# A change to a kernel

A Trainium2 kernel in raw Bass. Each change is traced through the code before it is run; then its result is given, and at the end why.

## The inputs

From the reference program:

~~~python
D_MODEL = 1024
BATCH = 1
SEQ = 256
DEPTH = 2
CHUNK = 64
Q_BLOCK = 128
MEM_LEN = 256
BRANCH_W = D_MODEL // 2
HEAD_DIM = 64
D_RNN = BRANCH_W
RNN_BLOCKS = 8
RNN_BLOCK_W = D_RNN // RNN_BLOCKS
CONV_W = 4
RG_C = 8.0
DSA_HEADS = BRANCH_W // HEAD_DIM
DSA_LATENT = 128
IDX_HEADS = 8
IDX_DIM = 64
TOPK_MAX = 256
FOX_HEADS = BRANCH_W // HEAD_DIM
MEM_HEADS = 4
MEM_HEAD_DIM = 128
NUM_BUCKETS = 32
MAX_DISTANCE = 128
D_FF = 2816
N_BRANCH = 3
EPS = 1e-6
NEG = -1e30
IN_SPLITS = (D_RNN, D_RNN,
             DSA_HEADS * HEAD_DIM, DSA_LATENT, IDX_HEADS * IDX_DIM, IDX_DIM, IDX_HEADS,
             FOX_HEADS * HEAD_DIM, FOX_HEADS * HEAD_DIM, FOX_HEADS * HEAD_DIM, FOX_HEADS,
             D_MODEL, D_MODEL, D_MODEL)
D_IN = sum(IN_SPLITS)
kernel_name = 'hybrid_chunk_causal_rglru_dsa_fox_block'
~~~

The reference program's inputs, by name, type and shape:

~~~text
x: float32 [1, 256, 1024]
mem: float32 [1, 256, 1024]
ffn1_norm: float32 [2, 1024]
ffn1_w_gu: float32 [2, 1024, 5632]
ffn1_w_down: float32 [2, 2816, 1024]
mix_norm: float32 [2, 1024]
w_in: float32 [2, 1024, 6864]
conv_w: float32 [2, 4, 512]
conv_b: float32 [2, 512]
rg_wa: float32 [2, 8, 64, 64]
rg_ba: float32 [2, 512]
rg_wx: float32 [2, 8, 64, 64]
rg_bx: float32 [2, 512]
rg_lambda: float32 [2, 512]
kv_norm: float32 [2, 128]
w_uk: float32 [2, 8, 64, 128]
w_uv: float32 [2, 8, 128, 64]
forget_bias: float32 [2, 8]
w_branch: float32 [2, 3, 512, 1024]
w_out: float32 [2, 1024, 1024]
xattn_norm: float32 [2, 1024]
mem_norm: float32 [2, 1024]
w_mq: float32 [2, 1024, 512]
w_mkv: float32 [2, 1024, 1024]
w_mo: float32 [2, 512, 1024]
ffn2_norm: float32 [2, 1024]
ffn2_w_gu: float32 [2, 1024, 5632]
ffn2_w_down: float32 [2, 2816, 1024]
t5_bias: float32 [32, 8]
final_norm: float32 [1024]
~~~

## The kernel

This version passes the check below. Parts that the changes do not touch are left out, as marked.

~~~python
from contextlib import ExitStack
import numpy as np
import concourse.bass as bass
from concourse import mybir
F32 = mybir.dt.float32
F32R = mybir.dt.float32r
ACT = mybir.ActivationFunctionType
ALU = mybir.AluOpType
AX_X = mybir.AxisListType.X
P = 128
SEQ = 256
D = 1024
KT = D // P
TT = SEQ // P
DEPTH = 2
# ... lines 16 to 19 left out
BT = BW // P
# ... lines 21 to 23 left out
BLOCKS = ((0, 0), (1, 0), (0, 1), (1, 1))
LAST_BLOCKS = ((0, 0), (0, 1), (1, 0), (1, 1))
# ... lines 26 to 30 left out
CONV_W = 4
# ... lines 32 to 36 left out
UC = 2048
HALF = UC // 2
RING = 3
MISC = 208
# ... lines 41 to 49 left out
SUMS_OF = (4, 4, 2, 4, 4, 4)
SSQ = sum(SUMS_OF)
# ... lines 52 to 66 left out
def qk_slots(s):
    if s % 2 == 0:
        return (0,) if s == 0 else ()
    return tuple(k for k in (s, s + 1) if k < STREAM)
def pv_pair(s):
    return (s - 3) // 2 if s % 2 and 3 <= s < STREAM + 3 else None
FFN_ORDER = [("tile", 0)]
for _i in range(PAIRS - 2):
    FFN_ORDER += [("tile", 2 * _i + 1), ("tile", 2 * _i + 2), ("down", _i)]
FFN_ORDER += [("tile", FT - 3), ("tile", FT - 2), ("tile", FT - 1), ("down", PAIRS - 2), ("down", PAIRS - 1)]
FFN_LOOP = PAIRS - 4
UP_LOADS = [sum(FFN_ORDER[e][0] == "tile" for e in range(c, RING * PAIRS, RING)) for c in range(RING)]
assert len(FFN_ORDER) == RING * PAIRS
class Plan:
    def __init__(self):
        self.units, self.jobs, self.bank, self.use = {}, {}, {}, {}
        self.uses = [0, 0, 0, 0]
        self.job_of = {}
        self.sum_no = {}
        self.last_sums = []
        self.turn = 0
        for st, n in (("ffn1", 0), ("ffn2", 3)):
            if st == "ffn2":
                self.mix()
            self.norm(n)
            for at, (kind, no) in enumerate(FFN_ORDER):
                self.units[(st, at)] = len(self.units)
                if kind == "tile":
                    for g in range(2):
                        self.job((st, no, g), 2 * (no % 2) + g)
                    self.job_of[(st, at)] = (st, no, 1)
                else:
                    self.sum((st, at), at == len(FFN_ORDER) - 1)
        assert len(self.units) % RING == 0
        self.sums = len(self.sum_no)
    def job(self, name, bank=None):
        if bank is None:
            bank = self.turn = (self.turn + 1) % 4
        self.jobs[name] = len(self.jobs)
        self.bank[name], self.use[name] = bank, self.uses[bank]
        self.uses[bank] += 1
    def acc_job(self, name):
        self.jobs[name] = len(self.jobs)
    def unit(self, name):
# ... lines 111 to 119 left out
    def w_unit(self, name):
        self.unit(name)
        if name[0] == "b":
            self.job((name, 0))
            self.job((name, 1))
            self.job_of[name] = (name, 1)
        else:
            self.job(name)
            self.job_of[name] = name
    def mix(self):
        self.norm(1, (0, 1))
        self.job("chan")
        self.job("ukT")
        self.norm(1, (2, 3))
        self.w_unit("xr0")
        self.job("row")
# ... lines 136 to 189 left out
PLAN = Plan()
# ... lines 191 to 207 left out
def block_kernel(nc, t, out):
    ctx = ExitStack()
    with ctx:
# ... lines 211 to 230 left out
        xr = at("xr", [P, BT, SEQ + CONV_W])
        gr = at("gr", [P, BT, SEQ])
# ... lines 233 to 244 left out
        act_hi, act_lo = act[:, 0, :, :], act[:, 1, :, :]
# ... lines 246 to 248 left out
        raw_hi, raw_lo = raw_act[:, 0, :, :], raw_act[:, 1, :, :]
# ... lines 250 to 258 left out
        qi = at("qi", [P, BT, SEQ])
        t5_score = at("t5_score", [P, 2, 2, SEQ], over="qc")
        vc = at("vc", [P, TT, BW])
        ki = at("ki", [P, SEQ])
        nat = at("nat", [P, TT, MISC], over="qc")
# ... lines 264 to 267 left out
        pt = at("pt", [P, 2, 2, 2, P])
# ... lines 269 to 289 left out
        ident = at("ident", [P, P])
        diag = at("diag", [P, TT, P])
        ones = at("ones", [P, P])
# ... lines 293 to 303 left out
        rstd = at("rstd", [P, TT])
        scaled_rstd = at("scaled_rstd", [P, TT])
# ... lines 306 to 315 left out
        work = ctx.enter_context(nc.psum_tensor("work", [P, 4, 512], F32))
# ... lines 317 to 320 left out
        def sem(name):
            return ctx.enter_context(nc.semaphore(name))
# ... lines 323 to 329 left out
        job_done = sem("job_done")
# ... lines 331 to 333 left out
        gains_landed = sem("gains_landed")
        first_gains_landed = sem("first_gains_landed")
        first_landed = [sem(f"first_landed{part}") for part in range(2)]
# ... lines 337 to 343 stand in the diff
        nt_scaled = sem("nt_scaled")
        cross_ready = sem("cross_ready")
        row_done = sem("row_done")
# ... lines 347 to 396 left out
        def wait_done(eng, l, name):
            eng.wait_ge(job_done, l * JOBS + PLAN.jobs[name] + 1)
        def wait_free(eng, l, name):
            b = PLAN.bank[name]
            eng.wait_ge(bank_free[b], l * PLAN.uses[b] + PLAN.use[name] + 1)
# ... lines 402 to 406 left out
        def wait_jobs(eng, l, evacuated, free=None):
# ... lines 408 to 416 left out
        def ps(name):
            return work[:, PLAN.bank[name], :]
# ... lines 419 to 428 left out
            return ps(("pv", j))[:, 0:2 * P].rearrange("p (a t) -> p a t", a=2)
# ... lines 430 to 433 left out
        def split_hi(eng, l, u, part, left, misc=False, up=None):
            slot, turn, u0 = u
            if part == 0:
                if up is not None:
                    eng.wait_ge(up_landed[slot], (l * (2 * UP_LOADS[slot]) + up + (slot != 0)) * 16)
                eng.wait_ge(landed[slot], (l * ROUNDS + turn + (slot != 0)) * 16)
# ... lines 440 to 442 left out
            kind = "misc" if misc else None
            eng.activation(halves(w_hi, slot, kind, part), halves(raw, slot, kind, part), ACT.Copy)\
               .then_inc(hi_ready, 1)
        def split_lo(eng, l, u, part, left=None, misc=False, up=None):
            slot, turn, u0 = u
            eng.wait_ge(hi_ready, l * (2 * UNITS) + u0 * 2 + part + 1)
            kind = "misc" if misc else None
            eng.tensor_tensor(halves(w_lo, slot, kind, part), halves(raw, slot, kind, part),
                              halves(w_hi, slot, kind, part).bitcast(F32), ALU.subtract).then_inc(lo_ready, 1)
# ... lines 452 to 463 left out
        def ffn_unit(st, at, i=0):
            base = PLAN.units[(st, 0)]
            return at % RING, i + (base + at) // RING, i * RING + (base + at)
        def up_of(st, at, i=0):
# ... lines 468 to 471 left out
        def wait_tile(eng, l, st, no, i=0):
            eng.wait_ge(job_done, l * JOBS + i * 4 + (PLAN.jobs[(st, no, 1)] + 1))
        def wait_tile_bank(eng, l, st, no, g, more, i=0):
# ... lines 475 to 478 left out
        def splits(eng, split, l, name, parts=(0, 1)):
            u = PLAN.units[name] + RING
            misc = u == PLAN.units["misc"]
            first = PLAN.units[("ffn2", 0)]
# ... lines 483 to 487 left out
        def _(sp):
            def load(l, u, src, dst=None):
                slot, turn, u0 = u
# ... lines 491 to 496 left out
            def ffn(l, st, w_gu, w_down):
                gu = w_gu[bass.ds(l, 1)].rearrange("o (k p) (g n) -> p (o k) g n", p=P, g=2)
                dn = w_down[bass.ds(l, 1)].rearrange("o (f p) n -> p (o f) n", p=P)
                def step(at, i=0):
                    u = ffn_unit(st, at, i)
                    kind, no = FFN_ORDER[at]
# ... lines 503 to 541 left out
            for l in range(DEPTH):
# ... lines 543 to 581 left out
                ffn(l, "ffn2", t["ffn2_w_gu"], t["ffn2_w_down"])
            sp.wait_ge(x_ready, 16 * (DEPTH - 1) + 16)
# ... lines 584 to 592 left out
        def _(g):
            g.memset(ident[:], 0.0)
# ... lines 595 to 597 left out
            g.memset(ones[:], 1.0)
# ... lines 599 to 601 left out
            g.affine_select(out=ident[:], in_=ident[:], compare_op=ALU.not_equal, fill=1.0, base=0,
                            pattern=[[-1, P]], channel_multiplier=1)
            g.affine_select(out=causal[:, P:SEQ], in_=causal[:, P:SEQ], compare_op=ALU.is_ge, fill=NEG, base=0,
                            pattern=[[-1, P]], channel_multiplier=1)
# ... lines 606 to 612 stand in the diff
                    g.tensor_scalar(ms[:, tt:tt + 1], ssq[:, tt, 0:1], ssq[:, tt, 1:2], EPS, ALU.add, ALU.add)
                else:
# ... lines 615 to 626 stand in the diff
                g.tensor_tensor(heads, heads, causal[:, P:SEQ].unsqueeze(1).to_broadcast([P, 2, P]), ALU.subtract)\
                 .then_inc(causal_ready, 1)
            def bias_and_score(l, s):
# ... lines 630 to 639 left out
            for tt in range(TT):
                power(0, 0, tt)
            g.wait_ge(consts_landed, 32)
            for first, n, b in bucket_runs():
                g.tensor_copy(brow[:, first:first + n], tab[:, b:b + 1].to_broadcast([HEADS, n]))
            g.memset(brow[:, SEQ - 1 + P:SEQ + P], 0.0)
            g.drain()
            g.wait_ge(job_done, PLAN.jobs[("ffn1", 2 * T5_PAIR, 1)] + 1)
# ... lines 648 to 654 left out
                            bass.AP(tensor=rows_dram, offset=SEQ - 1 - P - ROWS * a,
                                    ap=[[SEQ + P - 1, ROWS], [ROWS * (SEQ + P), HEADS], [1, SEQ]]))\
                 .then_inc(t5_landed, 16)
# ... lines 658 to 664 stand in the diff
                        causal_bias(0)
                    g.wait_ge(ri_ready, l * STREAM + s + 1)
                    s_len = P * ((s % 8) // 4 + 1)
                    g.tensor_tensor(lg[:, s % 2, :, 0:s_len], lg[:, s % 2, :, 0:s_len],
                                    ri[:, s % 2, :].unsqueeze(2).to_broadcast([P, 2, s_len]), ALU.mult)\
                     .then_inc(p_ready, 1)
                    if 0 < s < 4:
                        causal_bias(s)
                    if 8 <= s + 1 < STREAM:
# ... lines 674 to 683 stand in the diff
                for b in blocks:
                    tt, nh = b // 2, b % 2
                    order = BLOCKS if l < DEPTH else LAST_BLOCKS
                    a.wait_ge(x_ready, l * 16 + (4 * st + order.index((tt, nh)) + 1))
                    a.activation(junk[:, b, :], x[:, tt, nh * 512:nh * 512 + 512], ACT.Square,
                                 scale=D ** -0.5, accum_out=ssq[:, tt, nh:nh + 1]).then_inc(ssq_ready, 1)
            def norm_hi(l, n, k, dst, name):
                if k % 2 == 0:
                    wait_done(a, l, name)
                a.activation(dst[:, k, :], ps2(name)[:, k % 2, :], ACT.Copy, scale=gain[:, n, k:k + 1])\
                 .then_inc(act_hi_ready, 1)
            def norm_his(l, n, tiles=range(KT), dst=act_hi):
# ... lines 696 to 698 left out
            def rows_of_x(l, st, dst=act_hi):
                norm_his(l, st, range(4), dst)
                squares(l, st, (0, 1))
                norm_his(l, st, range(4, KT), dst)
                squares(l, st, (2, 3))
            def copy_out(l, name, dst, src=None, scale=1.0):
                wait_done(a, l, name)
                a.activation(dst, ps2(name) if src is None else src, ACT.Copy, scale=scale).then_inc(bank_of(name), 1)
            def ffn(l, st):
                def gated(no, i=0):
                    c = no % 2
                    wait_tile(a, l, st, no, i)
                    for g in range(2):
                        a.activation(gu_s[:, c, g, :], work[:, 2 * c + g, SEQ:2 * SEQ], ACT.Copy).then_inc(cross_ready, 1)
# ... lines 713 to 716 left out
                def h_high(no, i=0, dst=h_hi):
                    c = no % 2
                    a.wait_ge(h_f_ready, l * (2 * FT) + i * 2 + (tile_no(st, no) + 1))
                    a.activation(dst[:, c, :], h_f[:, c, :], ACT.Copy).then_inc(h_hi_ready, 1)
                def nxt(at, part, i=0):
                    kind, no = FFN_ORDER[at]
                    def left():
                        if kind == "tile":
# ... lines 725 to 736 left out
                def triple(n, i=0):
                    at = 1 + RING * n
                    tile(at, i)
                    tile(at + 1, i, False)
                    wait_sum(a, l, (st, at + 2), i + 1)
# ... lines 742 to 747 stand in the diff
                nxt(0, 0)
                silu(0)
                nxt(0, 1)
# ... lines 751 to 764 left out
                gated(FT - 1)
                silu(FT - 1)
                h_high(FT - 1, dst=last_hi)
# ... lines 768 to 773 stand in the diff
                    if j >= 2:
                        wait_evac(a, l, ("b" + kind[1] + "0", j % 2))
                    elif kind != "ga":
                        wait_evac(a, l, ("ba1" if kind == "gc" else "bc1", j % 2))
                    wait_done(a, l, name)
                    a.activation(gate[:, j % 2, :, :], ps2(name), ACT.Tanh, scale=0.5).then_inc(bank_of(name), 1)
                elif kind in ("qb", "qc", "kc"):
                    dst = {"qb": qb, "qc": qc, "kc": kc}[kind]
                    copy_out(l, name, dst[:, 2 * j:2 * j + 2, :])
                elif kind == "vc":
                    copy_out(l, name, vc[:, :, 256 * j:256 * j + 256])
                elif kind == "mk":
                    copy_out(l, name, mem_k[:, 2 * j:2 * j + 2, :])
            def first_split(l, c):
                def left():
                    if c == 0:
                        a.wait_ge(bank_free[3], l * PLAN.uses[3] + 1)
                    elif c == 1 and l:
                        wait_sum(a, l - 1, ("ffn2", RING * PAIRS - 2), 1)
# ... lines 793 to 796 left out
            def first_split_half(part):
                a.wait_ge(first_landed[part], 32)
                a.activation(halves(w_hi, 0, None, part), halves(raw, 0, None, part), ACT.Copy).then_inc(hi_ready, 1)
# ... lines 800 to 805 left out
            a.activation(soft[:, 0:1], minus_half[:, 0:1], ACT.Copy)
            for l in range(DEPTH):
# ... lines 808 to 817 left out
                rows_of_x(l, 1, raw_hi)
                splits(a, split_hi, l, ("ffn1", RING * PAIRS - 1))
                wait_done(a, l, "chan")
                a.activation(ch[:, 5:7, :].rearrange("p n m -> p (n m)"), ps("chan")[:, 5 * BT:7 * BT], ACT.Copy, scale=0.5)
# ... lines 822 to 830 stand in the diff
                        a.wait_ge(nt_scaled, l * 4 + kk // 2 + 1)
                    a.activation(act_hi[:, kk, :], ps2(("nt", 1, kk // 2))[:, kk % 2, :], ACT.Copy,
                                 scale=gain[:, 1, kk:kk + 1]).then_inc(act_hi_ready, 1)
                for j in range(2):
                    splits(a, split_hi, l, f"xr{j}")
                for j in range(2):
                    wait_done(a, l, f"gr{j}")
                    a.activation(gr[:, 2 * j:2 * j + 2, :], ps2(f"gr{j}"), ACT.Gelu_apprx_tanh)\
                     .then_inc(bank_of(f"gr{j}"), 1)
                    splits(a, split_hi, l, f"gr{j}")
                def rg_gates(m):
                    wait_done(a, l, ("rg", m))
                    a.activation(rg_r[:, m, :], ps2(("rg", m))[:, 0, :], ACT.Tanh, scale=0.5, bias=ch[:, 5, m:m + 1])
                    a.activation(rg_i[:, m, :], ps2(("rg", m))[:, 1, :], ACT.Tanh, scale=0.5, bias=ch[:, 6, m:m + 1])\
                     .then_inc(bank_of(("rg", m)), 1)
                wait_done(a, l, "nat")
                a.activation(nat[:], ps("nat")[:, 0:TT * MISC].rearrange("p (a n) -> p a n", a=TT), ACT.Copy)\
                 .then_inc(bank_of("nat"), 1)
                a.drain()
                for tt in range(TT):
                    a.activation(c_nat[:, tt, :], nat[:, tt, HD + HEADS:F_AT], ACT.Square,
# ... lines 852 to 863 left out
                wait_done(a, l, "ki")
                a.activation(ki[0:HD, :], ps("ki")[0:HD, 0:SEQ], ACT.Copy)
                a.activation(ki[HD:P, :], ps("ki")[0:HD, 0:SEQ], ACT.Copy).then_inc(bank_of("ki"), 1)
# ... lines 867 to 878 left out
                copy_out(l, "cT", c_t[:], ps("cT")[:, 0:SEQ])
# ... lines 880 to 885 left out
                for i in range(IDX_SLOTS):
                    blk, h, base, m = idx_slot_of(i)
                    s_len = P * (blk + 1)
                    wait_done(a, l, ("dots", i))
                    if i >= 2:
                        a.wait_ge(score_step, l * 8 + (i - 1))
                    a.activation(lg[:, i % 2, :, 0:s_len], ps2(("dots", i))[:, :, 0:s_len], ACT.Relu)\
                     .then_inc(bank_of(("dots", i)), 1)
                    if i == 2:
                        a.wait_ge(rg_v, l + 1)
                        a.activation(rg_r[:], xr[:, :, 0:SEQ], ACT.Sqrt, scale=-1.0).then_inc(rg_sqrt, 1)
                    if i == 6:
                        a.wait_ge(rg_h, l * 2 + 2)
                        a.activation(o_hi[0][:], gr[:], ACT.Copy).then_inc(oa_ready, 1)
# ... lines 900 to 902 left out
                for s in range(STREAM + 3):
                    if pv_pair(s) is not None:
                        j = pv_pair(s)
                        blk, pr = slot_of(2 * j)
                        wait_done(a, l, ("pv", j))
# ... lines 908 to 913 left out
                                 ps(("pt", k))[:, 0:2 * n_s * P].rearrange("p (h c t) -> p h c t", h=2, t=P))
# ... lines 915 to 927 left out
                            copy_out(l, ("vb", tt), v_b[:, tt, :], ps(("vb", tt)))
                    if s == 8:
                        a.dma_start(mem_x[:], t["mem"][0].rearrange("(a p) d -> p a d", p=P)).then_inc(mem_landed, 16)
                    if s == 10:
                        a.wait_ge(mem_landed, l * 16 + 16)
                        for b in range(2 * TT):
                            a.activation(mem_junk[:, b, :], mem_x[:, b // 2, (b % 2) * 512:(b % 2) * 512 + 512], ACT.Square,
                                         scale=D ** -0.5, accum_out=ssq[:, b // 2, b % 2:b % 2 + 1]).then_inc(ssq_ready, 1)
                    if s == 11:
                        a.wait_ge(rstd_ready, l * 12 + 8)
# ... lines 938 to 961 left out
                def mem_exp(s):
                    a.wait_ge(mmax_ready, l * MEM_SLOTS + s + 1)
                    if s >= 2:
                        wait_done(a, l, ("mpt", s - 2))
                    for j in range(2):
                        e = a.activation(lg[:, s % 2, j, :], mem_logits(s)[:, j, :], ACT.Exp,
                                         scale=scaled_rstd[:, s % 2:s % 2 + 1],
# ... lines 969 to 980 left out
                                 ps(("mpt", s)).rearrange("p (h c t) -> p h c t", h=2, t=P))
# ... lines 982 to 985 left out
                for s in range(MEM_SLOTS):
                    wait_done(a, l, ("mpv", s))
                    a.activation(o_hi[0][:, 2 * (s // 2):2 * (s // 2) + 2, (s % 2) * P:(s % 2) * P + P],
                                 ps(("mpv", s))[:, 0:2 * P].rearrange("p (h t) -> p h t", h=2), ACT.Copy)\
# ... lines 990 to 999 left out
            for tt in range(TT):
                if tt == 1:
                    squares(DEPTH, 0, (3,))
                a.wait_ge(rstd_ready, DEPTH * 12 + tt + 1)
# ... lines 1004 to 1007 left out
        def _(v):
            def norm_lo(l, n, k, hi, lo, name, order):
                if k % 2 == 0:
                    v.wait_ge(act_hi_ready, l * 48 + (order * 8 + k + 2))
# ... lines 1012 to 1018 left out
            def residual(l, st, scale=None, blocks=range(2 * TT)):
                for b in blocks:
# ... lines 1021 to 1023 left out
                    v.scalar_tensor_tensor(out=x[:, tt, cols], in0=acc[:, tt, cols],
                                           scalar=scaled_rstd[:, tt:tt + 1] if scale is None else scale,
                                           in1=x[:, tt, cols], op0=ALU.mult, op1=ALU.add).then_inc(x_ready, 1)
# ... lines 1027 to 1037 left out
            def ffn(l, st):
# ... lines 1039 to 1044 left out
                def scaled(no, i=0):
                    c = no % 2
                    v.drain()
                    if no == 0:
                        v.wait_ge(row_ready, 2 * l + (st == "ffn2") + 1)
                    v.tensor_tensor(gu_s[:, c, 0, :], gu_s[:, c, 0, :], rstd_row[:], ALU.mult).then_inc(gate_ready, 1)
                def product(no, i=0):
# ... lines 1052 to 1054 left out
                    v.tensor_tensor(h_f[:, c, :], h_s[:, c, :], gu_s[:, c, 1, :], ALU.mult).then_inc(h_f_ready, 1)
# ... lines 1056 to 1097 left out
            def filler(l, name):
                kind, j = name[:2], int(name[2])
                if kind[0] == "b":
                    for half in range(2):
# ... lines 1102 to 1104 left out
                        if kind == "ba":
                            wait_evac(v, l, f"ga{2 * j + half}")
                            v.scalar_tensor_tensor(out=m2, in0=g2, scalar=1.0, in1=ps2((name, half)), op0=ALU.add,
                                                   op1=ALU.mult).then_inc(bank_of((name, half)), 1)
                            continue
                        wait_evac(v, l, f"g{kind[1]}{2 * j + half}")
# ... lines 1111 to 1123 left out
            for l in range(DEPTH):
# ... lines 1125 to 1144 left out
                def scaled_xr(j):
                    wait_done(v, l, f"xr{j}")
                    v.tensor_tensor(xr[:, 2 * j:2 * j + 2, CONV_W - 1:CONV_W - 1 + SEQ], ps2(f"xr{j}"),
                                    rstd_row[:].unsqueeze(1).to_broadcast([P, 2, SEQ]), ALU.mult)\
                     .then_inc(bank_of(f"xr{j}"), 1)
                wait_evac(v, l, "row")
# ... lines 1151 to 1169 left out
                wait_evac(v, l, "chan")
# ... lines 1171 to 1182 left out
                wait_done(v, l, "fT")
                v.tensor_scalar(f_z[:], ps("fT")[0:HEADS, 0:SEQ], fb[:, bass.ds(l, 1)], None, ALU.add)\
                 .then_inc(bank_of("fT"), 1)
                v.drain().then_inc(fz_ready, 1)
                wait_evac(v, l, "nat")
                v.tensor_scalar(wi[:], nat[:, :, HD:HD + HEADS], HEADS ** -0.5, HD ** -0.5, ALU.mult, ALU.mult)
                v.wait_ge(params_landed, l * 192 + 192)
                for tt in range(TT):
                    v.wait_ge(rstd_ready, l * 12 + 5 + tt)
                    v.scalar_tensor_tensor(out=c_nat[:, tt, :], in0=nat[:, tt, HD + HEADS:F_AT], scalar=rstd[:, tt:tt + 1],
                                           in1=kvg[:], op0=ALU.mult,
                                           op1=ALU.mult).then_inc(c_ready, 1)
# ... lines 1195 to 1207 left out
                wait_evac(v, l, ("rg", BT - 1))
# ... lines 1209 to 1216 left out
                v.scalar_tensor_tensor(out=xr[:, :, 0:SEQ], in0=xr[:, :, 0:SEQ], scalar=1.0, in1=rg_r[:],
                                       op0=ALU.add, op1=ALU.mult).then_inc(rg_v, 1)
                splits(v, split_lo, l, "qi1")
                def index_scores(i):
# ... lines 1221 to 1223 left out
                    wait_evac(v, l, ("dots", i))
# ... lines 1225 to 1250 left out
                for s in range(STREAM + 3):
                    if s < STREAM:
# ... lines 1253 to 1258 left out
                        if s < 8:
                            if blk == 1:
                                v.wait_ge(causal_ready, l * 4 + s - 3)
                            v.scalar_tensor_tensor(out=lgs, in0=logits(s), scalar=-HD ** -0.5,
                                                   in1=fox_bias[:, 2 * pr:2 * pr + 2, 0:s_len], op0=ALU.mult,
# ... lines 1264 to 1268 left out
                        else:
                            v.wait_ge(t5_score_ready, l * 8 + s - 7)
                            v.scalar_tensor_tensor(out=lgs, in0=logits(s), scalar=-HD ** -0.5,
                                                   in1=t5_score[:, s % 2, :, 0:s_len], op0=ALU.mult, op1=ALU.subtract)
# ... lines 1273 to 1281 left out
                    if pv_pair(s) is not None:
                        j = pv_pair(s)
                        blk, pr = slot_of(2 * j)
                        v.wait_ge(o_part, l * O_PARTS + j + 1)
                        dst = (slice(0, P), slice(pr, pr + 2), slice(blk * P, blk * P + P))
# ... lines 1287 to 1293 stand in the diff
                    if s < 8:
                        sc = score[:, s // 4, 0:P * (s // 4 + 1)]
                        for _ in range(2):
                            v.max(top8[:], sc)
# ... lines 1298 to 1300 left out
                        if s % 4 == 3:
                            v.tensor_scalar(sc, sc, 0.5 * TAKEN, NEG, ALU.is_gt, ALU.mult).then_inc(score_ready, 1)
                    if 13 <= s < 17:
                        for k in (2 * (s - 13), 2 * (s - 13) + 1):
                            norm_lo(l, 4, k, mem_hi, mem_lo, ("mt", k // 2), 3)
                    filler(l, FILL[s])
                splits(v, split_lo, l, FILL[STREAM + 2])
                for name in AFTER:
                    filler(l, name)
                    if name[:2] == "bb":
                        for j in (2 * int(name[2]), 2 * int(name[2]) + 1):
                            v.wait_ge(mrg_hi_ready, l * 4 + j + 1)
                            v.scalar_tensor_tensor(out=mrg_lo[:, 2 * j:2 * j + 2, :], in0=merged[:, 2 * j:2 * j + 2, :],
                                                   scalar=0.5, in1=mrg_hi[:, 2 * j:2 * j + 2, :].bitcast(F32), op0=ALU.mult,
# ... lines 1315 to 1331 left out
                for s in range(MEM_SLOTS):
# ... lines 1333 to 1335 left out
                    if s < TT:
                        v.wait_ge(rstd_ready, l * 12 + 9 + s)
# ... lines 1338 to 1345 left out
                for s in range(MEM_SLOTS):
                    v.wait_ge(o_part, l * O_PARTS + STREAM // 2 + s + 1)
                    dst = (slice(0, P), slice(2 * (s // 2), 2 * (s // 2) + 2), slice((s % 2) * P, (s % 2) * P + P))
                    v.tensor_tensor(o_lo[0][dst], ps(("mpv", s))[:, 0:2 * P].rearrange("p (h t) -> p h t", h=2),
                                    o_hi[0][dst].bitcast(F32), ALU.subtract).then_inc(bank_of(("mpv", s)), 1)
# ... lines 1351 to 1365 left out
                else:
                    def final_scale(tt):
                        v.drain()
                        v.wait_ge(rstd_ready, DEPTH * 12 + tt + 1)
                        v.tensor_scalar(final_out[:, tt, 512:D], final_out[:, tt, 512:D], rstd[:, tt:tt + 1], None,
                                        ALU.mult).then_inc(out_ready[1], 1)
# ... lines 1372 to 1376 left out
        def _(pe):
            def ready(l, u, part=1):
                slot, turn, u0 = u
                pe.wait_ge(lo_ready, l * (2 * UNITS) + u0 * 2 + (part + 1 + 2 * RING))
            def transposed(l, n, k, tt):
                mm = pe.transpose(ps2(("nt", n, k // 2))[:, k % 2, tt * P:tt * P + P],
                                  x[:, tt, k * P:(k + 1) * P], ident[:])
                if tt == TT - 1 and k % 2:
                    mm.then_inc(job_done, 1)
# ... lines 1386 to 1394 left out
            def late_transposes(l, n, meanwhile=None):
# ... lines 1396 to 1401 left out
                for k in (4, 5):
                    transposed(l, n, k, 1)
                for k in (6, 7):
# ... lines 1405 to 1411 stand in the diff
            def hi_split(l, u, part):
                pe.wait_ge(hi_ready, l * (2 * UNITS) + u[2] * 2 + part + 1)
            def products(kn, late=False):
                half = kn // 2
                if late:
                    first = [(n, k) for ks in (range(half), range(half, kn)) for n in (0, 1) for k in ks]
                    return first + [(2, k) for k in range(kn)]
                return [(n, k) for n in range(3) for k in range(kn)]
            def operands_ready(l, u, n, k, kn, order=None):
                if k % (kn // 2) == 0 and n < 2:
                    (hi_split, ready)[n](l, u, k // (kn // 2))
                if order is not None and k % 2 == 0:
                    if n == 0:
# ... lines 1425 to 1437 stand in the diff
                        first = k * (UC // kn) + col + m * P
                        mm = pe.matmul(ps2(job)[:, m, :], ww[:, slot, first:first + P], xx[:, k, :],
                                       start=(n == 0 and k == 0 and m == 0), stop=(n == 2 and k == kn - 1),
                                       skip_group_check=True)
                mm.then_inc(job_done, 1)
            def rows(l, u, out_ps, cols, x_hi, x_lo):
                slot = u[0]
                xw = ((x_hi, w_hi), (x_hi, w_lo), (x_lo, w_hi))
                for n, k in products(KT):
                    operands_ready(l, u, n, k, KT)
                    xx, ww = xw[n]
                    for tt in range(TT):
                        mm = pe.matmul(out_ps(tt), xx[:, k, tt * P:tt * P + P],
                                       ww[:, slot, k * 256 + cols[0]:k * 256 + cols[1]],
                                       start=(n == 0 and k == 0 and tt == 0), stop=(n == 2 and k == KT - 1),
                                       skip_group_check=True)
                return mm
            def v_unit(l, name, x_hi, x_lo):
                wait_free(pe, l, name)
                rows(l, unit(name), lambda tt: ps2(name)[:, tt, :], (0, 256), x_hi, x_lo).then_inc(job_done, 1)
            def sum_unit(l, u, a_hi, a_lo, k0, first, last, kk_wait=None, norm=None, blocks=BLOCKS):
                slot = u[0]
                def group(kk, tt, nh):
                    for n, (xx, ww) in enumerate(((a_hi, w_hi), (a_hi, w_lo), (a_lo, w_hi))):
                        mm = pe.matmul(acc[:, tt, nh * 512:nh * 512 + 512], xx[:, k0 + kk, tt * P:tt * P + P],
                                       ww[:, slot, kk * D + nh * 512:kk * D + nh * 512 + 512],
                                       start=(first and kk == 0 and n == 0), stop=(last and kk == 1 and n == 2),
# ... lines 1465 to 1487 left out
            def ffn(l, st, n):
                def gate_up(at, i=0, middle=None):
# ... lines 1490 to 1494 left out
                    for k in range(KT):
# ... lines 1496 to 1505 left out
                        for g in range(2):
# ... lines 1507 to 1509 left out
                            if k == KT - 1:
                                mm.then_inc(job_done, 1)
# ... lines 1512 to 1521 left out
                pe.wait_ge(row_ready, 2 * l + (st == "ffn2") + 1)
# ... lines 1523 to 1539 left out
            def filler(l, name):
                kind, j = name[:2], int(name[2])
# ... lines 1542 to 1552 left out
                    two_tiles(l, name, x_hi=mem_hi, x_lo=mem_lo, needs=[("mt", i) for i in range(4)])
# ... lines 1554 to 1567 left out
            pe.transpose(work[:, 3, 0:16], gains_in[0:16, :], ident[0:16, 0:16]).then_inc(setup_pe, 1)
            for l in range(DEPTH):
# ... lines 1570 to 1573 left out
                if l == 0:
                    pe.wait_ge(gain_ready, 1)
                    pe.wait_ge(gains_landed, 4 * 16)
                    pe.transpose(work[:, 3, 0:80], gains_in[:], ident[0:80, 0:80]).then_inc(setup_pe, 1)
                    keep_busy(16)
                ffn(l, "ffn1", 0)
                def params():
                    wait_free(pe, l, "chan")
                    pe.wait_ge(params_landed, l * 192 + 192)
                    pe.matmul(ps("chan")[:, 0:8 * BT], chan_in[:], ident[0:8 * BT, 0:8 * BT], start=True, stop=True)\
                      .then_inc(job_done, 1)
                    wait_free(pe, l, "ukT")
                    for m in range(BT):
                        mm = pe.transpose(ps("ukT")[:, m * P:m * P + P], w_uk[:, m, :], ident[:])
                    mm.then_inc(job_done, 1)
                late_transposes(l, 1, params)
                def rg_gates(m):
                    wait_free(pe, l, ("rg", m))
                    for n, w in enumerate((wa, wx)):
# ... lines 1593 to 1604 stand in the diff
                wait_free(pe, l, "nat")
                rows(l, u, lambda tt: ps("nat")[:, tt * MISC:tt * MISC + MISC], (0, MISC), act_hi, act_lo)\
                    .then_inc(job_done, 1)
# ... lines 1608 to 1610 left out
                wait_jobs(pe, l, ["nat"], "fT")
                for tt in range(TT):
                    mm = pe.transpose(ps("fT")[0:HEADS, tt * P:tt * P + P], nat[:, tt, F_AT:MISC], ident[:])
                mm.then_inc(job_done, 1)
                wait_free(pe, l, "ki")
                for tt in range(TT):
                    mm = pe.transpose(ps("ki")[0:HD, tt * P:tt * P + P], nat[:, tt, 0:HD], ident[:])
                mm.then_inc(job_done, 1)
                two_tiles(l, "qi0")
# ... lines 1620 to 1622 left out
                wait_free(pe, l, "cT")
                for tt in range(TT):
                    mm = pe.transpose(ps("cT")[:, tt * P:tt * P + P], c_nat[:, tt, :], ident[:])
                mm.then_inc(job_done, 1)
                two_tiles(l, "qi1")
                for i in range(IDX_SLOTS):
                    blk, h, base, m = idx_slot_of(i)
                    s_len = P * (blk + 1)
                    wait_jobs(pe, l, ["ki", f"qi{m // 2}"], ("dots", i))
# ... lines 1632 to 1634 left out
                    mm.then_inc(job_done, 1)
                    if i in IDX_FILL:
                        filler(l, IDX_FILL[i])
                for s in range(STREAM + 3):
                    for k in qk_slots(s):
# ... lines 1640 to 1642 left out
                        wait_jobs(pe, l, [f"qc{pr // 2}", f"kc{pr // 2}"] if k < 8 else [f"qb{pr // 2}", ("kb", pr // 2)])
# ... lines 1644 to 1648 left out
                        mm.then_inc(job_done, 1)
                    if pv_pair(s) is not None:
                        n = pv_pair(s)
                        for k in (2 * n, 2 * n + 1):
                            blk, pr = slot_of(k)
                            values = vc if k < 8 else v_b
                            wait_jobs(pe, l, [("pt", k)] + (["vc0", "vc1"] if k < 8 else [("vb", 0), ("vb", 1)]), ("pv", n))
# ... lines 1656 to 1660 left out
                        mm.then_inc(job_done, 1)
                    if 0 <= s - 1 < STREAM:
# ... lines 1663 to 1665 left out
                        wait_free(pe, l, ("pt", k))
                        for j in range(2):
                            for c in range(n_s):
                                col = (j * n_s + c) * P
                                mm = pe.transpose(ps(("pt", k))[:, col:col + P], lg[:, k % 2, j, c * P:c * P + P], ident[:])
                        mm.then_inc(job_done, 1)
                    if s in (2, 3):
                        wait_jobs(pe, l, ["ukT", "cT"], ("kb", s - 2))
# ... lines 1674 to 1676 left out
                        mm.then_inc(job_done, 1)
                    if s == 8:
                        for tt in range(TT):
                            wait_jobs(pe, l, ["cT"], ("vb", tt))
                            pe.matmul(ps(("vb", tt)), c_t[:, tt * P:tt * P + P], w_uv[:].rearrange("p h d -> p (h d)"),
                                      start=True, stop=True).then_inc(job_done, 1)
                    if 13 <= s < 17:
                        pe.wait_ge(mem_scaled, (l + 1) * TT)
                        wait_free(pe, l, ("mt", s - 13))
# ... lines 1686 to 1689 left out
                        mm.then_inc(job_done, 1)
# ... lines 1691 to 1700 left out
                for s in range(MEM_SLOTS):
                    wait_jobs(pe, l, [f"mk{s // 2}", f"mq{s // 2}"])
# ... lines 1703 to 1706 left out
                    mm.then_inc(job_done, 1)
                for j in range(2):
                    v_unit(l, f"mv{j}", mem_hi, mem_lo)
                    for s in (2 * j, 2 * j + 1):
                        pe.wait_ge(mp_ready, l * MEM_SLOTS + s + 1)
                        wait_free(pe, l, ("mpt", s))
                        for h in range(2):
                            for c in range(2):
                                mm = pe.transpose(ps(("mpt", s))[:, (2 * h + c) * P:(2 * h + c + 1) * P],
                                                  lg[:, s % 2, h, c * P:c * P + P], ident[:])
                        mm.then_inc(job_done, 1)
                for s in range(MEM_SLOTS):
                    wait_jobs(pe, l, [("mpt", s), f"mv{s // 2}"], ("mpv", s))
# ... lines 1720 to 1722 left out
                            mm = pe.matmul(ps(("mpv", s))[:, j * P:j * P + P], mem_v[:, c, h * P:h * P + P],
                                           mem_pt[s // 2][:, s % 2, j, c, :], start=(c == 0), stop=(c == 1))
                    mm.then_inc(job_done, 1)
                for j in range(2):
                    sum_unit(l, unit(f"mo{j}"), o_hi[0], o_lo[0], 2 * j, j == 0, j == 1,
                             lambda kk, j=j: wait_jobs(pe, l, [("mpv", 2 * j), ("mpv", 2 * j + 1)]), (l, 3))
# ... lines 1729 to 1747 left out
~~~

## The check

Each version is built for the chip and then run in the instruction-level simulator with its race detector on. The run must end, and the outputs must be finite and agree with the reference within bounds. A version can fail by a data race, a semaphore race, a deadlock, NaN or inf, wrong values, a read of memory that it has not written, or a refusal by the build. The simulator fills memory that was never written with NaN and refuses most reads of bytes that still belong to an earlier tile. The race detector takes semaphore waits and drains, with what follows from them, as order. Queue order serves between TensorE's matmuls and transposes, except in the row-tile case below; on another engine it does not order a compute instruction's write after an earlier compute instruction's read, whatever the distance. It also counts as data races, when nothing orders them, two engines on one PSUM bank and 32-partition quadrant, reads included; two matmuls from different row tiles of one tiling mode into one bank and quadrant; and two Pool instructions in which different Q7 cores both read or both write the same 16 partitions, the cores being counted from each operand's start partition. A wait on an engine's compute instruction covers its earlier compute instructions. Most reads of SBUF or PSUM bytes last written under another tensor's name are refused, padding included.

## Change 1, to the kernel above

~~~diff
--- before.py
+++ after.py
@@ -337,7 +337,7 @@
         consts_landed = sem("consts_landed")
         params_landed = sem("params_landed")
         ssq_ready = sem("ssq_ready")
-        mix_diag = sem("mix_diag")
+        diag_ready = sem("diag_ready")
         rstd_ready = sem("rstd_ready")
         act_hi_ready = sem("act_hi_ready")
         nt_evacuated = sem("nt_evacuated")
@@ -606,7 +606,7 @@
             g.affine_select(out=chunked[:, P + CHUNK:SEQ], in_=chunked[:, P + CHUNK:SEQ], compare_op=ALU.is_ge,
                             fill=NEG, base=-CHUNK, pattern=[[0, CHUNK]], channel_multiplier=1)
             g.drain().then_inc(consts_ready, 1)
-            def power(l, n, tt, diagonal=True):
+            def power(l, n, tt):
                 step = (SUMS_OF + SUMS_OF[:1])[n] // TT
                 g.wait_ge(ssq_ready, l * SSQ + (sum(SUMS_OF[:n]) + step * (tt + 1)))
                 if step == 2:
@@ -615,12 +615,9 @@
                     g.tensor_scalar(ms[:, tt:tt + 1], ssq[:, tt, 0:1], 1.0 / LAT, EPS, ALU.mult, ALU.add)
                 g.drain()
                 e = g.tensor_tensor(rstd[:, tt:tt + 1], ms[:, tt:tt + 1], minus_half[:, 0:1], ALU.pow)
-                if diagonal:
+                if n == 4:
                     g.drain()
-                    e = g.tensor_scalar(diag[:, tt, :], ident[:], rstd[:, tt:tt + 1], None, ALU.mult)
-                    if n in (0, 4, 5, 6):
-                        e = g.tensor_scalar(scaled_rstd[:, tt:tt + 1], rstd[:, tt:tt + 1],
-                                            float(P) ** -0.5 if n == 4 else 0.5, None, ALU.mult)
+                    e = g.tensor_scalar(scaled_rstd[:, tt:tt + 1], rstd[:, tt:tt + 1], float(P) ** -0.5, None, ALU.mult)
                 e.then_inc(rstd_ready, 1)
             def causal_bias(pr):
                 heads = fox_bias[:, 2 * pr:2 * pr + 2, P:SEQ]
@@ -658,7 +655,7 @@
             for l in range(DEPTH):
                 for n in (1, 2):
                     for tt in range(TT):
-                        power(l, n, tt, False)
+                        power(l, n, tt)
                 for s in range(STREAM):
                     if s == 0:
                         g.wait_ge(bias_landed, l * 32 + 32)
@@ -674,10 +671,10 @@
                         bias_and_score(l, s + 1)
                     if s == 10:
                         for tt in range(TT):
-                            power(l, 3, tt, False)
+                            power(l, 3, tt)
                 for n in range(4, len(SUMS_OF) + 1):
                     for tt in range(TT):
-                        power(l, n, tt, l + 1 < DEPTH or n < len(SUMS_OF))
+                        power(l, n, tt)
         @block.scalar
         def _(a):
             def squares(l, st, blocks=range(2 * TT)):
@@ -742,6 +739,7 @@
                     h_high(2 * n + 2, i)
                     for part in range(2):
                         nxt(at + 2, part, i)
+                diagonals(l, 10 if st == "ffn2" else 0, True)
                 gated(0)
                 a.wait_ge(row_done, 2 * l + (st == "ffn2") + 1)
                 a.activation(rstd_row[:], acc2(0)[:, 0, :], ACT.Copy).then_inc(row_ready, 1)
@@ -768,6 +766,12 @@
                 if st == "ffn1":
                     splits(a, split_hi, l, (st, at + 2))
                     splits(a, split_hi, l, (st, at + 3))
+            def diagonals(l, first, scaled=False):
+                for tt in range(TT):
+                    a.wait_ge(rstd_ready, l * 12 + first + tt + 1)
+                    a.activation(diag[:, tt, :], ident[:], ACT.Copy, scale=rstd[:, tt:tt + 1]).then_inc(diag_ready, 1)
+                    if scaled:
+                        a.activation(scaled_rstd[:, tt:tt + 1], rstd[:, tt:tt + 1], ACT.Copy, scale=0.5)
             def filler(l, name):
                 kind, j = name[:2], int(name[2])
                 if kind[0] == "g" and kind != "gr":
@@ -822,9 +826,7 @@
                 a.activation(ch[:, 0:5, :].rearrange("p n m -> p (n m)"), ps("chan")[:, 0:5 * BT], ACT.Copy)
                 a.activation(ch[:, 7, :], ps("chan")[:, 7 * BT:8 * BT], ACT.Copy).then_inc(bank_of("chan"), 1)
                 copy_out(l, "ukT", w_uk[:], ps("ukT").rearrange("p (m c) -> p m c", m=BT))
-                for tt in range(TT):
-                    a.wait_ge(rstd_ready, l * 12 + 3 + tt)
-                    a.activation(diag[:, tt, :], ident[:], ACT.Copy, scale=rstd[:, tt:tt + 1]).then_inc(mix_diag, 1)
+                diagonals(l, 2)
                 copy_out(l, "row", rstd_row[:], ps("row")[:, 0:SEQ])
                 for kk in range(KT):
                     if kk % 2 == 0:
@@ -1287,7 +1289,7 @@
                         v.tensor_tensor(o_lo[j < 4][dst], pv_ps(j), o_hi[j < 4][dst].bitcast(F32),
                                         ALU.subtract).then_inc(bank_of(("pv", j)), 1)
                     splits(v, split_lo, l, ahead, (1,))
-                    if s == 0:
+                    if s == 4:
                         v.wait_ge(oa_ready, l * 1 + 1)
                         v.tensor_tensor(o_lo[0][:], gr[:], o_hi[0][:].bitcast(F32), ALU.subtract)
                         v.drain().then_inc(oa_lo_ready, 1)
@@ -1405,7 +1407,7 @@
                     for tt in range(TT):
                         transposed(l, n, k, tt)
             def rstd_rows(l, st):
-                pe.wait_ge(rstd_ready, l * 12 + (12 if st == "ffn2" else 2))
+                pe.wait_ge(diag_ready, l * (3 * TT) + (6 if st == "ffn2" else 2))
                 for tt in range(TT):
                     mm = pe.matmul(acc2(0)[:, 0, tt * P:tt * P + P], ones[:], diag[:, tt, :], start=True, stop=True)
                 mm.then_inc(row_done, 1)
@@ -1425,13 +1427,15 @@
                         pe.wait_ge(act_hi_ready, l * 48 + ORDER_OF[order] * 8 + k + 2)
                     elif n == 2:
                         wait_nt(pe, l, order, k // 2)
-            def two_tiles(l, name, col=0, x_hi=act_hi, x_lo=act_lo, kn=KT, job=None, order=None, needs=()):
+            def two_tiles(l, name, col=0, x_hi=act_hi, x_lo=act_lo, kn=KT, job=None, order=None, needs=(), middle=None):
                 job = job or name
                 u = unit(name)
                 slot = u[0]
                 wait_jobs(pe, l, needs, job)
                 xw = ((x_hi, w_hi), (x_hi, w_lo), (x_lo, w_hi))
                 for n, k in products(kn, order is not None):
+                    if middle and n == 1 and k == 0:
+                        middle()
                     operands_ready(l, u, n, k, kn, order)
                     xx, ww = xw[n]
                     for m in range(2):
@@ -1593,12 +1597,13 @@
                         mm = pe.matmul(ps2(("rg", m))[:, n, :], w[:, m, :], xc[:, m, :], start=True, stop=True)
                     mm.then_inc(job_done, 1)
                 two_tiles(l, "xr0", x_hi=raw_hi, x_lo=raw_lo, order="raw")
-                wait_free(pe, l, "row")
-                pe.wait_ge(mix_diag, l * TT + TT)
-                for tt in range(TT):
-                    mm = pe.matmul(ps("row")[:, tt * P:tt * P + P], ones[:], diag[:, tt, :], start=True, stop=True)
-                mm.then_inc(job_done, 1)
-                two_tiles(l, "xr1", x_hi=raw_hi, x_lo=raw_lo)
+                def mix_row():
+                    wait_free(pe, l, "row")
+                    pe.wait_ge(diag_ready, l * (3 * TT) + 4)
+                    for tt in range(TT):
+                        mm = pe.matmul(ps("row")[:, tt * P:tt * P + P], ones[:], diag[:, tt, :], start=True, stop=True)
+                    mm.then_inc(job_done, 1)
+                two_tiles(l, "xr1", x_hi=raw_hi, x_lo=raw_lo, middle=mix_row)
                 two_tiles(l, "gr0", order=1)
                 two_tiles(l, "gr1")
                 u = unit("misc")
~~~

### Trace

1. Hunks in order.
 - Semaphore `mix_diag` becomes `diag_ready`.
 - Pool `power` drops its flag. It no longer writes `diag`, and writes `scaled_rstd` only for n == 4. Three call sites follow.
 - ScalarE `ffn` gains `diagonals(l, 10 or 0, True)` before `gated(0)`. The new helper writes `diag` and, when scaled, `scaled_rstd`.
 - The mix loop becomes `diagonals(l, 2)`.
 - VectorE computes `o_lo[0]` at s == 4 instead of s == 0.
 - TensorE `rstd_rows` waits on `diag_ready`.
 - `two_tiles` gets `middle`, and the "row" matmuls move inside the xr1 unit.

2. Do the `rstd_ready` thresholds name the right norm? Each `power` increments once: n=0 gives 1,2; n=1 gives 3,4; n=2 gives 5,6; n=3 gives 7,8; n=4 gives 9,10; n=5 gives 11,12; n=6 gives 13,14, which is the next layer's 1,2. `diagonals` waits `l * 12 + first + tt + 1`. First=0 gives 1,2, first=2 gives 3,4 and first=10 gives 11,12. For l=1, first=0 gives 13,14. All match.

3. `diag_ready` gets 2 from ffn1, 2 from mix and 2 from ffn2, so 6 per layer. The waits are l*6+2, l*6+4 and l*6+6, or 8, 10 and 12 for l=1. ScalarE is the only incrementer, in program order, and TensorE the only printed waiter. No wait can be met by a different increment.

4. Is the `scaled_rstd` value lost for some norm? Old code wrote it for n in (0, 4, 5, 6). Now n=0, n=5 and the n=6 of layer 0 come from ScalarE with 0.5, and n=4 from Pool with P**-0.5. At layer 1, n=6 had the flag False, so nothing was written there before either.

5. The ScalarE write of `scaled_rstd` carries no increment. Can VectorE's `residual` read it early? After `diagonals`, ScalarE issues `gated(0)` and then the `rstd_row` copy with `.then_inc(row_ready, 1)`. VectorE's `scaled(0)` waits `row_ready` at 2*l + (st == "ffn2") + 1 before its down sums are used. A wait on an engine's compute instruction covers its earlier compute instructions, so both columns are ordered before the residual.

6. Overwrites of `scaled_rstd`. Layer 1 ffn1 overwrites column 0 after `rstd_ready` 13. Pool waited for `squares` blocks 0 and 1. Block (0,1) is index 2 of `BLOCKS`, so that square waited for three residual blocks, which include both tt=0 reads. Column 1 needs all four.
 Pool's n=4 write follows later ScalarE squares, which order it after ScalarE's ffn1 write and the ffn1 residual. ScalarE's ffn2 write follows 11: that Pool increment waited for ScalarE squares issued after `mem_exp`, so its reads and Pool's write are ordered.

7. Overwrites of `rstd`, now read by ScalarE in ffn. The next writer after ffn1 is `power(l, 1, tt)`, which waits for `ssq_ready` from ScalarE squares issued after `diagonals`. After ffn2 it is n=6, also behind later squares. In the mix, n=2 waits for the `c_nat` squares, which come after `diagonals(l, 2)`. `ms` is reused at n+1; the chain there passes through a ScalarE wait on rstd_ready for n=0, 1 and 5. The rest are as before, with the n=4 drain kept.

8. `diag` reuse. Before the mix writes, ScalarE has waited `row_done` in ffn1. Before the ffn2 writes, it has waited for job "row" in `copy_out`. Before the next layer's ffn1, it has waited for the ffn2 `row_done`. So the matmul reads are finished each time. `ident` was completed by a Pool drain before any `rstd_ready`. `ones` reaches TensorE through Pool, `rstd_ready`, ScalarE and `diag_ready`. A [P, 1] scale on an ACTIVATE is legal by the Trainium skill's ScalarE page, and the operands are SBUF.

9. Does `diagonals` in ffn close a cycle? It waits only for Pool, and Pool's norm waits only for squares. ScalarE then waits for tile 0 in `gated(0)`, wherever TensorE places `rstd_rows`. TensorE waits for `diag_ready`, already issued ahead of `gated(0)`. No cycle. `acc2(0)` keeps its protection too, since `diag_ready` 2 and 6 imply `rstd_ready` 2 and 12.

10. "row" within xr1. `wait_jobs` for xr1 now runs before the row matmuls. Could xr1's bank be held by something evacuated after `copy_out(l, "row", ...)`? ScalarE reads the `("nt", 1, ...)` tiles after that copy. If those used the four work banks, there would be a cycle. `acc_job` records a job with no bank, and `transposed` has no `wait_free`; four nt tiles kept until `nt_scaled`, along with chan, ukT and xr0, cannot fit in four work banks. They must be in `acc`.
 The work turns are then chan 1, ukT 2, xr0 3, row 0, xr1 1. The xr1 bank was last used by chan, evacuated before `diagonals(l, 2)`. The lines of `norm` and after "row" are left out, but the printed ones give this.

11. Job order: the plan numbers xr0, then row, then the next units. `mix_row` increments `job_done` before xr1's last matmul does, so row keeps the lower number. `mm` inside `mix_row` is local, and xr1's `mm` is set by later matmuls. `products(KT)` contains (1, 0) once, so `middle` runs once. Row is in bank 0 and xr1 in bank 1, so the row `start=True` clears no bit of xr1's open group; the Trainium skill's PSUM page limits the clear to one bank.

12. Does xr1's first pass wait for something behind row? For n=0 it waits `hi_split` parts 0 and 1 of unit 34. ScalarE splits units three ahead: 34 comes with ffn1 position 31, and 35 with position 32, both ahead of `copy_out` row. The low parts are waited for in `operands_ready` after `middle()`, so VectorE's wait on the row evacuation cannot block row.

13. The `o_lo[0]` move. `oa_ready` comes from i == 6, long before. `o_hi[0]` and `o_lo[0]` are next written for j >= 4, at s = 2*4+3 = 11, so s=4 is still before them; j < 4 uses index 1. `gr` has no printed writer between s == 0 and s == 4. Can TensorE need `oa_lo_ready` before VectorE's s=4? That depends on the place of "ba0" in `FILL`, which is left out. The subtraction stands ahead of `filler(l, FILL[s])`, so "ba0" at slot 4 or later works, and an earlier slot would deadlock. ScalarE requires ga0 and ga1 before ba0, which places it some slots in. Nothing printed shows it before 4.

14. Weighing: counts, values, overwrites and bank order close. The riskiest access is VectorE's read of ScalarE-written `scaled_rstd`, closed by `row_ready` on the later `rstd_row` copy. The remaining doubt is the unseen slot of "ba0". The forecast is a pass.

Verdict before the run: it passes the check (chance of passing: 83 in 100).

### Result

The version passed the check.

## Why change 1 passed

A near version deadlocked:

~~~text
DeadlockException: Deadlock detected!
simulate(): machine quiescent with 15 timeline(s) still parked — deadlock:
  Core 0: ACT waits for PE, PE waits for ACT.
  The program has branches, so an instruction said to be still to come may never run.
  Core 0: ACT is stuck at I-1291 (Activation, kernel.py:711): job_done (Sem114) is 55 and must be >= 56. PE I-60
~~~

From that version to this one:

~~~diff
--- before.py
+++ after.py
@@ -78,8 +78,4 @@
 UP_LOADS = [sum(FFN_ORDER[e][0] == "tile" for e in range(c, RING * PAIRS, RING)) for c in range(RING)]
 assert len(FFN_ORDER) == RING * PAIRS
-KEPT = {"chan": (2, 75), "ukT": (4, 75), "row": (4, 10), "xr": (54, 90), "gr": (54, 40), "nat": (54, 20),
-        "rg": (9, 25), "fT": (2, 15), "ki": (2, 60), "qi": (54, 40), "cT": (2, 40), "dots": (5, 10), "pt": (5, 25),
-        "pv": (8, 50), "kb": (9, 20), "vb": (4, 20), "mt": (9, 60), "g": (54, 30), "b": (27, 45), "q": (54, 30),
-        "k": (54, 30), "v": (54, 30), "mk": (54, 30), "mq": (54, 30), "mv": (54, 30), "mpt": (5, 20), "mpv": (9, 25)}
 class Plan:
     def __init__(self):
@@ -87,7 +83,7 @@
         self.uses = [0, 0, 0, 0]
         self.job_of = {}
-        self.clock, self.free = 0, [0, 0, 0, 0]
         self.sum_no = {}
         self.last_sums = []
+        self.turn = 0
         for st, n in (("ffn1", 0), ("ffn2", 3)):
             if st == "ffn2":
@@ -106,9 +102,5 @@
     def job(self, name, bank=None):
         if bank is None:
-            kind = name[0] if isinstance(name, tuple) else name
-            work, kept = next((KEPT[p] for p in (kind, kind[:2], kind[0]) if p in KEPT))
-            bank = min(range(4), key=lambda b: (self.free[b], b))
-            self.clock += work
-            self.free[bank] = self.clock + kept
+            bank = self.turn = (self.turn + 1) % 4
         self.jobs[name] = len(self.jobs)
         self.bank[name], self.use[name] = bank, self.uses[bank]
~~~

The weak place is the bank of "xr1". `two_tiles` runs `wait_jobs(pe, l, needs, job)` before its loop, and `mix_row` now issues "row" inside that loop. "xr1" must therefore not sit in row's bank. `bank = self.turn = (self.turn + 1) % 4` gives chan 1, ukT 2, xr0 3, row 0, xr1 1. Bank 1 needs only chan's evacuation, which ScalarE does before `diagonals(l, 2)`.

The near version picked the bank with the lowest estimate. Chan took 0 (free 77), ukT 1 (81), xr0 2 (150), row 3 (74), so xr1 took 3 again. TensorE then waited for row's evacuation before issuing row, while ScalarE waited in `copy_out(l, "row", ...)` for row's job.

The message fits. Counting 44 FFN tile jobs, 4 norm jobs, 2 norm, chan, ukT, 2 norm and xr0 gives 55, and row is 56: "job_done (Sem114) is 55 and must be >= 56". The norm jobs are counted from the pair numbering, since that body is left out. The TensorE wait is not shown in full, so that half of the pair is likely.

The deciding rule comes from the code: an in-order engine cannot wait for the evacuation of a job it issues later.

On a chip. No chip run of this version is shown, and a pass in the simulator leaves that open.

The trace in hindsight. The forecast was right. Step 10 decided it, with the correct banks and the right cycle test; step 12 closed the other wait ahead of row.

Step 13 is false in "ScalarE requires ga0 and ga1 before ba0": the wait is VectorE's, `wait_evac(v, l, f"ga{2 * j + half}")` in its `filler`. The placement drawn from it was a guess about `FILL`. The pass settles in the simulator that VectorE's move to s == 4 closes no cycle.

Step 10's placing of the "nt" tiles in `acc` is inferred from `acc_job` and the missing `wait_free`, because the defining lines are left out. Step 12's split of unit 34 at position 31 also leans on lines not fully printed.

To carry over. When a job is moved inside another job's matmul loop, compute both PSUM banks from the allocator: the outer job's bank wait, taken first, must not need the inner job's evacuation or anything the evacuating engine does after it.
